# A change to a kernel

A Trainium2 kernel in Tile. Each change is traced through the code before it is run; then its result is given, and at the end why.

## The inputs

From the reference program:

~~~python
D_MODEL = 1024
BATCH = 1
SEQ = 512
DEPTH = 2
DEC_BATCH = 1
DEC_SEQ = 256
PAST_LEN = 128
N_EVEN = (DEPTH + 1) // 2
N_ODD = DEPTH // 2
NORM_EPS = 1e-6
ROPE_THETA = 10000.0
CHUNK = 128
SSD_HEADS = 16
SSD_HEAD_DIM = 64
SSD_WIDTH = SSD_HEADS * SSD_HEAD_DIM
SSD_GROUPS = 2
SSD_HPG = SSD_HEADS // SSD_GROUPS
SSD_STATE = 128
SSD_CONV = 5
SSD_CONV_CH = SSD_WIDTH + 2 * SSD_GROUPS * SSD_STATE
RET_HEADS = 8
RET_QK_DIM = 64
RET_V_DIM = 128
RET_QK_WIDTH = RET_HEADS * RET_QK_DIM
RET_V_WIDTH = RET_HEADS * RET_V_DIM
EV_SPLITS = (SSD_WIDTH, SSD_CONV_CH, 2 * SSD_HEADS, RET_QK_WIDTH, RET_QK_WIDTH, RET_V_WIDTH, RET_V_WIDTH)
EV_PROJ = sum(EV_SPLITS)
EV_MIX = SSD_WIDTH + RET_V_WIDTH
ATT_HEADS = 16
ATT_HEAD_DIM = 64
ATT_WIDTH = ATT_HEADS * ATT_HEAD_DIM
DILATED_PATTERNS = ((128, 1), (512, 4), (2048, 16))
GMLP_GROUPS = 8
GMLP_GROUP_DIM = 64
GMLP_WIDTH = GMLP_GROUPS * GMLP_GROUP_DIM
GMLP_CHUNK = 128
OD_PROJ = sum(OD_SPLITS)
FFN_HIDDEN = 4 * D_MODEL
~~~

The reference program's inputs, by name, type and shape:

~~~text
x_prompt: float32 [1, 512, 1024]
x_sample: float32 [1, 256, 1024]
norm_mix_pre: float32 [2, 1024]
norm_mix_post: float32 [2, 1024]
norm_ffn_pre: float32 [2, 1024]
norm_ffn_post: float32 [2, 1024]
ffn_w1: float32 [2, 1024, 4096]
ffn_w2: float32 [2, 4096, 1024]
ev_in_proj: float32 [1, 1024, 5664]
ev_conv_w: float32 [1, 5, 1536]
ev_conv_b: float32 [1, 1536]
ssd_dt_bias: float32 [1, 2, 16]
ssd_a_log: float32 [1, 2, 16]
ssd_d: float32 [1, 16]
ssd_norm_w: float32 [1, 1024]
ret_decay: float32 [1, 2, 8]
ret_gn_w: float32 [1, 1024]
ev_out_proj: float32 [1, 2048, 1024]
od_in_proj: float32 [1, 1024, 4096]
gmlp_norm_w: float32 [1, 512]
gmlp_ws: float32 [1, 8, 128, 128]
gmlp_bs: float32 [1, 8, 128]
od_out_proj: float32 [1, 1536, 1024]
~~~

## The kernel

This version passes the check below. Parts that the changes do not touch are left out, as marked.

~~~python
import math
from contextlib import ExitStack
from functools import partial
from itertools import chain, islice
import numpy as np
import concourse.bass as bass
import concourse.tile as tile
from concourse import mybir
F32 = mybir.dt.float32
F32R = mybir.dt.float32r
I32 = mybir.dt.int32
AF = mybir.ActivationFunctionType
ALU = mybir.AluOpType
PSUM = bass.MemoryType.PSUM
NP, NS = 512, 256
NT = NP + NS
SEQN = (NP, NS)
SEQ0 = (0, NP)
BLOCKS = ((0, 0, 256), (0, 256, 256), (1, 0, 256))
WHOLE = ((0, 0, 512), (1, 0, 256))
CH = 128
NKT = 8
EPS = 1e-6
NEG = -1.0e30
WP = 300
FT = 1
FTL = 36
FT2 = 6
# ... lines 29 to 34 left out
class Trunk:
    def __init__(self, ctx, tc, I, outs):
        self.tc, self.nc, self.I, self.outs, self.ctx = tc, tc.nc, I, outs, ctx
    def defer(self, n, f):
        self.late.append([n, f])
    def tick(self):
        for i in self.late:
            i[0] -= 1
        while self.late and self.late[0][0] <= 0:
            self.late.pop(0)[1]()
    def settle(self):
        while self.late:
            self.late.pop(0)[1]()
# ... lines 48 to 53 stand in the diff
        self.ps = ctx.enter_context(tc.tile_pool(name="ps", bufs=1, space=PSUM))
        nc.scalar.preload_act_table_set("natural_log_exp_and_others")
        self.pv = self.cp.tile([128, PV_COLS], F32, name="pv")
        self.ident = self.cp.tile([128, 128], F32, name="ident")
# ... lines 58 to 64 stand in the diff
        return self.ps.tile([128, 512], F32, tag="m", name="mps", bufs=3)
    def tps(self):
        return self.ps.tile([128, 512], F32, tag="t", name="tps", bufs=2)
    def g0(self, name, dt=F32):
        return self.hp.tile([128, 512], dt, tag="g0", name=name, bufs=5)
    def g1(self, name, dt=F32):
        return self.hp.tile([128, 256], dt, tag="g1", name=name, bufs=7)
    def gs(self, s, name, dt=F32):
        return (self.g0, self.g1)[s](name, dt)
    def nw(self, kind, layer, k):
        c = PV_NORM + (kind * 2 + layer) * 8 + k
        return self.pv[:, c:c + 1]
    def wsplit(self, src, shape):
        nc = self.nc
        raw = self.wp.tile([128, 1024], F32, tag="raw", name="raw", bufs=3)
        hi = self.wp.tile([128, 1024], F32R, tag="whi", name="whi", bufs=4)
        lo = self.wp.tile([128, 1024], F32R, tag="wlo", name="wlo", bufs=4)
        nc.sync.dma_start(out=raw, in_=src)
        p = self.tc.cur_priority
        self.tc.cur_priority = max(p - WP, 0)
        nc.scalar.activation(out=hi, in_=raw, func=AF.Copy)
        nc.vector.tensor_tensor(out=lo, in0=raw, in1=hi, op=ALU.subtract)
# ... lines 87 to 94 stand in the diff
        for i, b in enumerate(BLOCKS):
            if i == 1:
                pre.rest()
            if lead:
                yield from lead(b)
            for w, evac in zip(ws, evacs):
                yield from self.dense_a(w, pre.h, b, evac)
    def dense_a(self, w, h, b, evac):
        nc = self.nc
        hi, lo = w
        s, c0, n = b
# ... lines 106 to 108 left out
        for k in range(NKT):
            nc.tensor.matmul(o, lhsT=hi[:, k, :], rhs=hh[k][:, sl], start=k == 0, stop=False)
            nc.tensor.matmul(o, lhsT=hi[:, k, :], rhs=hl[k][:, sl], start=False, stop=False)
            nc.tensor.matmul(o, lhsT=lo[:, k, :], rhs=hh[k][:, sl], start=False, stop=k == NKT - 1)
            if k % 2 and k < NKT - 1:
                self.tick()
                yield
        evac(s, o, c0, n)
        self.tick()
        yield
    def unit_b(self, src, h, evac):
        w = [self.wsplit(src[j], (4, 256)) for j in range(2)]
        for c in range(6):
            yield from self.dense_b(w, h, c, evac)
    def units_b(self, srcs, pre, evacs):
        ws = [[self.wsplit(src[j], (4, 256)) for j in range(2)] for src in srcs]
        for i, b in enumerate(BLOCKS):
            if i == 1:
                pre.rest()
            for w, evac in zip(ws, evacs):
                for c in (2 * i, 2 * i + 1):
                    yield from self.dense_b(w, pre.h, c, evac)
    def dense_b(self, w, h, c, evac):
        nc = self.nc
        s, cs = (0, c) if c < 4 else (1, c - 4)
        hh, hl = h[s]
        sl = slice(cs * CH, cs * CH + CH)
        ps = self.dps()
# ... lines 137 to 148 left out
    def quarter(self, src, hid, acc, first, after=None, w0=None):
        nc = self.nc
        def part(s, c0, n, m, w):
            hi, lo = w
            hh, hl = hid[s]
            o = self.dps()[:, 0:n]
            ms = slice((m % 2) * 128, (m % 2) * 128 + 128)
            sl = slice(c0, c0 + n)
            for k in range(4):
                nc.tensor.matmul(o, lhsT=hi[:, k, ms], rhs=hh[k][:, sl], start=k == 0, stop=False)
                nc.tensor.matmul(o, lhsT=hi[:, k, ms], rhs=hl[k][:, sl], start=False, stop=False)
                nc.tensor.matmul(o, lhsT=lo[:, k, ms], rhs=hh[k][:, sl], start=False, stop=k == 3)
                if k == 1:
                    self.tick()
                    yield
            if first:
                nc.scalar.activation(out=acc[s][m][:, sl], in_=o, func=AF.Copy)
            else:
                with self.tc.high_priority():
                    nc.vector.tensor_tensor(out=acc[s][m][:, sl], in0=acc[s][m][:, sl], in1=o, op=ALU.add)
            self.tick()
            yield
        if after is None:
            for j in range(4):
                w = w0 if j == 0 and w0 else self.wsplit(src[j], (4, 256))
                for m in (2 * j, 2 * j + 1):
                    for b in WHOLE:
                        yield from part(*b, m, w)
        else:
            ws = [self.wsplit(src[j], (4, 256)) for j in range(4)]
            for i, b in enumerate(BLOCKS):
                st = after.begin()
                for m in range(8):
                    run(part(*b, m, ws[m // 2]))
                    after.step(b, st, m)
                    if m == (EM if after.prek else EL) and i > 0:
                        last()
                last = partial(after.end, b, st)
            after.finish(last)
    def new_acc(self):
        return [[self.hp.tile([128, SEQN[s]], F32, tag=f"a{s}", name=f"acc{s}", bufs=8) for _ in range(8)]
                for s in range(2)]
    def rsqrt(self, a, n):
        nc = self.nc
        y = self.cp.tile([128, 8], F32, tag="rsq_y", name="rsq_y", bufs=3)[:, 0:n]
        u = self.cp.tile([128, 8], F32, tag="rsq_u", name="rsq_u", bufs=2)[:, 0:n]
# ... lines 195 to 197 left out
        for _ in range(3):
# ... lines 199 to 206 left out
    def rstd(self, sqs, n, y=None, eps=None):
        nc = self.nc
        ps = self.tps()[:, 0:n]
        for i, sq in enumerate(sqs):
            if i > 0 and i == len(sqs) - 1 and eps is not None:
                self.spread(eps, n // CH, ps, add=True, end=False)
            nc.tensor.matmul(ps, lhsT=self.ones, rhs=sq, start=i == 0, stop=i == len(sqs) - 1 and (eps is None or i > 0))
        if len(sqs) == 1 and eps is not None:
            self.spread(eps, n // CH, ps, add=True)
# ... lines 216 to 229 stand in the diff
        self.nc.vector.tensor_scalar(out=dg, in0=self.ident, scalar1=r, scalar2=None, op0=ALU.mult)
        return dg
    def spread(self, r, n, ps, add=False, end=True):
        nc = self.nc
        for j in range(n):
            nc.tensor.matmul(ps[:, j * CH:(j + 1) * CH], lhsT=self.ones, rhs=self.diag(r[:, j:j + 1]), start=not add, stop=not add or end and j == n - 1)
    def new_h(self):
        return [[[], []], [[], []]]
def run(steps):
    for _ in steps:
        pass
def weave(steps, fill, per):
    due = 0.0
    for _ in steps:
        due += per
        while due >= 1:
            due -= 1
            next(fill, None)
def zip_steps(a, b):
    while True:
        live = False
# ... lines 251 to 259 left out
def by_seq(t):
    return [[[x[:, SEQ0[s]:SEQ0[s] + SEQN[s]] for x in part] for part in t] for s in range(2)]
class PreNorm:
    def __init__(self, T, kind, layer):
        self.T, self.kind, self.layer = T, kind, layer
        self.rest = lambda: None
        self.done = set()
        self.first = kind == layer == 0
        self.hw = [[T.hp.tile([128, NT], F32R, tag="h", name="h", bufs=16) for _ in range(8)] for _ in range(2)]
        self.h = by_seq(self.hw)
        self.rb = [T.cp.tile([128, SEQN[s]], F32, tag=f"rb{s}", name=f"rb{s}", bufs=1) for s in range(2)]
        self.rc = [T.cp.tile([128, 4], F32, tag=f"rc{s}", name=f"rc{s}", bufs=2) for s in range(2)]
    def tile(self, b, k, x):
        s, c0, n = b
# ... lines 274 to 281 stand in the diff
        late = not self.first
        sqs = []
        for k in range(8):
            if k % 2 == 0:
                pair = T.g0("psq")
            sq = pair[:, 256 * (k % 2):256 * (k % 2) + 256]
            if self.first and s == 0 and k % 2 == 0:
                nc.gpsimd.tensor_tensor(out=sq, in0=xs[k], in1=xs[k], op=ALU.mult)
            else:
                nc.scalar.activation(out=sq, in_=xs[k], func=AF.Square)
            if k == 0 or not late and k % 2 == 0:
                sqs.append(sq)
            else:
                eng = nc.gpsimd if late or k % 4 == 1 else nc.vector
                eng.tensor_tensor(out=sqs[-1], in0=sqs[-1], in1=sq, op=ALU.add)
        T.defer(FT if self.first else FTL, partial(self.sums, b, sqs))
    def need(self, b):
        while b not in self.done:
            self.T.late.pop(0)[1]()
    def sums(self, b, sqs):
# ... lines 302 to 319 stand in the diff
        ps = T.tps()
        for j in range(n // CH):
            nc.tensor.matmul(ps[:, j:j + 1], lhsT=self.rb[s][:, c0 + j * CH:c0 + (j + 1) * CH], rhs=T.ident[:, 0:1],
                             start=True, stop=True)
        nc.vector.tensor_copy(self.rc[s][:, c0 // CH:(c0 + n) // CH], ps[:, 0:n // CH])
        self.done.add(b)
class PostNorm:
    def __init__(self, T, acc, post, xsrc, pre, xdst, eps=None):
# ... lines 328 to 333 stand in the diff
            self.pre.xs = self.acc
        return []
# ... lines 336 to 348 stand in the diff
        xr = []
        for k in range(0, NKT, 2):
            t = T.g0("xr")
            nc.sync.dma_start(out=t.rearrange("p (k t) -> p k t", k=2),
                              in_=self.xsrc[k:k + 2, :, tok].rearrange("k p t -> p k t"))
            xr += [t[:, 0:256], t[:, 256:512]]
        r = T.rstd(st, n, eps=None if self.eps is None else self.eps[s][:, c0 // CH:(c0 + n) // CH])
        xs = [self.acc[s][k][:, c0:c0 + n] for k in range(NKT)]
        def scale(k):
# ... lines 358 to 366 stand in the diff
                scale(k)
                add(k, nc.vector if k in (3, 5, 7) else nc.gpsimd)
        else:
            for k in range(NKT):
                scale(k)
# ... lines 372 to 384 stand in the diff
class Strassen:
    def __init__(self, T, pool, pre, xs, layer, hidD):
        self.T, self.nc, self.pool, self.pre, self.xs, self.hidD = T, T.nc, pool, pre, xs, hidD
        self.src = T.I[f"f1_{layer}"]
    def first(self, n):
        T, nc = self.T, self.nc
        ws = []
        p = T.tc.cur_priority
        T.tc.cur_priority = max(p - WP0, 0)
        for i in range(n):
            raw = T.wp.tile([128, 1024], F32, tag="raw", name="raw", bufs=3)
            nc.sync.dma_start(out=raw, in_=self.src[i])
            hi, lo = (self.slot()[:, 0:1024] for _ in range(2))
            nc.scalar.activation(out=hi, in_=raw, func=AF.Copy)
            nc.vector.tensor_tensor(out=lo, in0=raw, in1=hi, op=ALU.subtract)
            ws.append([t.rearrange("p (a b) -> p a b", b=128) for t in (hi, lo)])
        T.tc.cur_priority = p
        return ws
    def slot(self):
        return self.pool.tile([128, 4 * HF], F32R, tag="ht", name="ht", bufs=8)
    def blocks(self):
        T, nc, pre = self.T, self.nc, self.pre
        neg = T.cp.tile([128, 8], F32, tag="rsq_y", name="negw", bufs=3)[:, 0:4]
        c = PV_NORM + (pre.kind * 2 + pre.layer) * 8
        nc.vector.tensor_scalar(out=neg, in0=T.pv[:, c:c + 4], scalar1=-1.0, scalar2=None, op0=ALU.mult)
        self.t = [[], []]
        x0, x1 = self.xs
        for k in range(4):
            hi, lo = (self.slot().rearrange("p (i t) -> p i t", i=4) for _ in range(2))
            self.t[0].append(hi)
            self.t[1].append(lo)
# ... lines 416 to 434 left out
    def weights(self, u):
        T, nc = self.T, self.nc
        raw = [T.wp.tile([128, 1024], F32, tag="raw", name="raw", bufs=3) for _ in range(2)]
        s12, s34 = (self.pool.tile([128, 1024], F32, tag="sw", name="sw", bufs=3) for _ in range(2))
        for i in range(2):
            nc.sync.dma_start(out=raw[i], in_=self.src[2 * u + i])
        a11, a12, a21, a22 = raw[0][:, 0:512], raw[0][:, 512:1024], raw[1][:, 0:512], raw[1][:, 512:1024]
        s1, s2, s3, s4 = s12[:, 0:512], s12[:, 512:1024], s34[:, 0:512], s34[:, 512:1024]
        p = T.tc.cur_priority
        T.tc.cur_priority = max(p - WP, 0)
        w = {}
        def split(x, names):
            n = x.shape[1]
            hi, lo = (T.wp.tile([128, 1024], F32R, tag=t, name=t, bufs=4)[:, 0:n] for t in ("whi", "wlo"))
            nc.scalar.activation(out=hi, in_=x, func=AF.Copy)
            nc.vector.tensor_tensor(out=lo, in0=x, in1=hi, op=ALU.subtract)
            for j, name in enumerate(names):
                w[name] = [t[:, 512 * j:512 * j + 512].rearrange("p (k c) -> p k c", k=4) for t in (hi, lo)]
        tt = nc.gpsimd.tensor_tensor
        split(raw[0], ("11", "12"))
        tt(out=s1, in0=a21, in1=a22, op=ALU.add)
        tt(out=s2, in0=s1, in1=a11, op=ALU.subtract)
        split(s12, ("s1", "s2"))
        tt(out=s3, in0=a11, in1=a21, op=ALU.subtract)
        tt(out=s4, in0=a12, in1=s2, op=ALU.subtract)
        split(s34, ("s3", "s4"))
        split(a22, ("22",))
        T.tc.cur_priority = p
        return w
    def product(self, w, b, o, first, last):
        nc = self.nc
        if isinstance(b, int):
            hh, hl = ([t[:, b - 1] for t in part] for part in self.t)
        else:
            k0, sl = (0 if b[0] == "1" else 4), (slice(0, HF) if b[1] == "1" else slice(HF, NT))
            hh, hl = ([t[:, sl] for t in part[k0:k0 + 4]] for part in self.pre.hw)
        hi, lo = w
        for k in range(4):
# ... lines 473 to 475 left out
            nc.tensor.matmul(o, lhsT=lo[:, k, :], rhs=hh[k], start=False, stop=last and k == 3, **f)
    def put(self, m, half, c, psum=False, act=False):
        T, nc = self.T, self.nc
        o = T.hp.tile([128, 512], F32, tag="a0", name="hc", bufs=8)[:, 0:HF]
        if act:
            with T.tc.high_priority():
                nc.scalar.activation(out=o, in_=c, func=AF.Relu)
            nc.scalar.activation(out=o, in_=o, func=AF.Square)
        else:
            nc.vector.scalar_tensor_tensor(out=o, in0=c, scalar=0.0, in1=c, op0=ALU.max, op1=ALU.mult)
# ... lines 486 to 492 stand in the diff
        def add(out, ps, x):
            with hp():
                nc.vector.tensor_tensor(out=out, in0=x, in1=ps, op=ALU.add)
        def copy(ps):
            p = g()
            with hp():
                nc.scalar.activation(out=p, in_=ps, func=AF.Copy)
# ... lines 500 to 549 left out
class StrassenK:
    def __init__(self, T, pool, layer, hidD, acc):
        self.T, self.nc, self.pool, self.layer, self.hidD, self.acc = T, T.nc, pool, layer, hidD, acc
# ... lines 553 to 556 left out
        T, nc, pool = self.T, self.nc, self.pool
# ... lines 558 to 585 left out
        T, nc = self.T, self.nc
        p = T.tc.cur_priority
        T.tc.cur_priority = max(p - WP, 0)
# ... lines 589 to 598 left out
        T.tc.cur_priority = p
    def weights(self, j):
        T, nc = self.T, self.nc
        raw = [T.wp.tile([128, 1024], F32, tag="raw", name="raw", bufs=3) for _ in range(2)]
        s12, s34 = (self.pool.tile([128, 1024], F32, tag="sw", name="sw", bufs=3) for _ in range(2))
        for g, r in zip(self.gs, raw):
            nc.sync.dma_start(out=r, in_=T.I[f"f2_{self.layer}"][g][j])
        v = [r.rearrange("p (k m c) -> p m k c", k=4, m=2) for r in raw]
        a11, a21, a12, a22 = v[0][:, 0], v[0][:, 1], v[1][:, 0], v[1][:, 1]
        s1, s2, s3, s4 = (s[:, 512 * i:512 * i + 512].rearrange("p (k c) -> p k c", k=4) for s in (s12, s34) for i in range(2))
        p = T.tc.cur_priority
        T.tc.cur_priority = max(p - WP, 0)
        w = {}
        def parts(n):
            return [T.wp.tile([128, 1024], F32R, tag=t, name=t, bufs=4)[:, 0:n] for t in ("whi", "wlo")]
        def split(x, hi, lo):
            nc.scalar.activation(out=hi, in_=x, func=AF.Copy)
            nc.vector.tensor_tensor(out=lo, in0=x, in1=hi, op=ALU.subtract)
        def split_sums(x, names):
            pl = parts(1024)
            split(x, *pl)
            for i, name in enumerate(names):
                w[name] = [t[:, 512 * i:512 * i + 512].rearrange("p (k c) -> p k c", k=4) for t in pl]
        tt = nc.gpsimd.tensor_tensor
        tt(out=s1, in0=a21, in1=a22, op=ALU.add)
        tt(out=s2, in0=s1, in1=a11, op=ALU.subtract)
        split_sums(s12, ("s1", "s2"))
        tt(out=s3, in0=a11, in1=a21, op=ALU.subtract)
        tt(out=s4, in0=a12, in1=s2, op=ALU.subtract)
        pl = parts(1024)
        split(raw[1], *pl)
        for m, name in enumerate(("12", "22")):
            w[name] = [t.rearrange("p (k m c) -> p m k c", k=4, m=2)[:, m] for t in pl]
        split_sums(s34, ("s3", "s4"))
        w["11"] = [t.rearrange("p (k c) -> p k c", k=4) for t in parts(512)]
        split(a11, *w["11"])
        T.tc.cur_priority = p
        return w
# ... lines 637 to 645 left out
        hi, lo = w
# ... lines 647 to 654 left out
    def group(self, gs, last):
        T, nc = self.T, self.nc
# ... lines 657 to 659 left out
        hp = T.tc.high_priority
        for j in range(4):
# ... lines 662 to 709 left out
                pr(w["22"], 4, W, False, True)
                add(W, 1, 0)
                V = d()
                pr(w["s1"], 1, V, True, True)
                add(V, 1, 1)
                add(V, 0, 1)
            if last:
# ... lines 717 to 723 stand in the diff
    with tc.tile_pool(name=f"ffn{layer}", bufs=1) as pool:
        hidD = tc.dram_tile([8, 4, 128, NT], F32, name=f"hidD{layer}")
        S = Strassen(T, pool, pre, pre.xs, layer, hidD)
        def evac(s, o, c0, n, m):
            gt = T.g0 if n == 512 else T.g1
            r = gt("fr")
            with tc.high_priority():
                nc.scalar.activation(out=r, in_=o, func=AF.Relu)
                nc.scalar.activation(out=r, in_=r, func=AF.Square)
            nc.sync.dma_start(out=hidD[m // 4, m % 4][:, SEQ0[s] + c0:SEQ0[s] + c0 + n], in_=r)
        srcs = [S.src[m] for m in range(NSTD)]
        evacs = [partial(evac, m=m) for m in range(NSTD)]
        run(T.units_a(S.first(4), pre, evacs))
# ... lines 737 to 743 stand in the diff
        acc = T.new_acc()
        pn = PostNorm(T, acc, (3, layer), xsrc, nxt, xdst, pre.rc)
        K = StrassenK(T, pool, layer, hidD, acc)
        pairs = [g for g in GROUPS if isinstance(g, tuple)]
        for i, g in enumerate(GROUPS):
            if isinstance(g, tuple):
# ... lines 750 to 763 stand in the diff
HD = 8
DF = 12
SR0 = 1.9
SR1 = 2.2
RR0 = 3.6
RR1 = 2.4
def softplus(T, pool, v, n, tag):
# ... lines 771 to 787 left out
class Even:
    def __init__(self, T, pool, pre):
        self.T, self.nc, self.pool, self.h, self.rb, self.rc, self.pre = T, T.nc, pool, pre.h, pre.rb, pre.rc, pre
        tc, nc, I = T.tc, T.nc, T.I
        self.acsD = tc.dram_tile([2, 6, 16, 128], F32, name="acsD")
        self.zd = tc.dram_tile([2, 4, 128, NT], F32, name="zd")
        self.retD = tc.dram_tile([2, 6, 128, 1536], F32, name="retD")
        self.mixD = tc.dram_tile([4, 4, 128, NT], F32, name="mixD0")
        self.cc, self.raw = {}, {}
# ... lines 797 to 807 left out
    def s0(self, name):
        return self.pool.tile([128, 512], F32, tag="s0", name=name, bufs=4)
    def proj_dt(self, b, w):
        T, nc = self.T, self.nc
        s, c0, n = b
# ... lines 813 to 830 left out
        T, nc, pool, I = self.T, self.nc, self.pool, self.T.I
        ps = self.dtp
# ... lines 833 to 855 left out
    def dt_sums(self):
        T, nc, pool, I, la = self.T, self.nc, self.pool, self.T.I, self.la
# ... lines 858 to 862 left out
        self.bias = pool.tile([128, 192], F32, tag="dt_bias", name="bias", bufs=1)
# ... lines 864 to 873 left out
        T, nc, pool, I, acs = self.T, self.nc, self.pool, self.T.I, self.acs
# ... lines 875 to 881 left out
    def conv(self, s, o, c0, n, ch, out):
        nc = self.nc
        if c0 == 0:
            raw = self.raw[s, ch] = self.pool.tile([128, SEQN[s] + 4], F32, tag=f"cr{s}", name="raw", bufs=3 if s == 0 else 2)
            nc.gpsimd.memset(raw[:, 0:2], 0.0)
            nc.gpsimd.memset(raw[:, SEQN[s] + 2:SEQN[s] + 4], 0.0)
        raw = self.raw[s, ch]
# ... lines 889 to 906 left out
    def ssd_proj(self, g, first=None):
        T, nc, pool, I = self.T, self.nc, self.pool, self.T.I
        base = 10 * g
        xtok = [pool.tile([128, 512], F32, tag="xtok", name="xtok", bufs=7) for _ in range(6)]
# ... lines 911 to 926 left out
        srcs = [I["evA"][base + i] for i in (4, 5, 0, 1, 2, 3)]
        evacs = [partial(evac_bc, i=0), partial(evac_bc, i=1)] + [partial(evac_x, k=k) for k in range(4)]
        if g == 0:
            yield from T.units_a(first[1:], self.pre, evacs[0:3], partial(self.proj_dt, w=first[0]))
            self.dt_tables()
            srcs, evacs = srcs[3:], evacs[3:]
        self.x = xtok, btok, bc
        for src, evac in zip(srcs, evacs):
            yield from T.unit_a(src, self.h, evac)
    def gates(self, g):
        T, nc, I = self.T, self.nc, self.T.I
        for k in range(4):
            def evac(s, o, c0, n, k=k):
# ... lines 940 to 951 left out
        T, nc = self.T, self.nc
        xw = self.pool.tile([128, 512], F32, tag="xtok", name="xw", bufs=7)
# ... lines 954 to 957 left out
        ps = T.mps()
        nc.tensor.matmul(ps, lhsT=btok[c], rhs=xw, start=True, stop=True)
# ... lines 960 to 966 left out
    def back_states(self, g):
        xtok, btok, bc = self.x
        self.hb = {}
        for c1, c0 in ((3, 0), (5, 4)):
            for c in range(c1, c0, -1):
                self.hb[c - 1] = self.pool.tile([128, 512], F32, tag="hb", name="hb", bufs=4)
                self.state_in(1, c, g, xtok, btok, self.hb.get(c) if c < c1 else None, self.hb[c - 1])
                yield
    def ssd(self, g):
        T, nc, pool = self.T, self.nc, self.pool
        xtok, btok, bc = self.x
        half = spread = iter(())
        hf = parts = None
        for c in range(-1, 6):
            n, old = c + 1, parts
            if n < 6:
                s, last = (0, 3) if n < 4 else (1, 5)
# ... lines 984 to 1019 left out
            sq = self.s0("gsq")
# ... lines 1021 to 1026 left out
    def ssd_decay(self, g, c, q, hs, ct, cb):
        T, nc = self.T, self.nc
# ... lines 1029 to 1031 left out
        es, cs = [], []
        for d in range(2):
# ... lines 1034 to 1044 left out
            nc.gpsimd.affine_select(out=v3(r), in_=v3(r), pattern=[[0, 4], [sg, 128]], compare_op=ALU.is_ge,
                                    fill=NEG, base=0, channel_multiplier=-sg)
# ... lines 1047 to 1060 left out
        T, nc = self.T, self.nc
# ... lines 1062 to 1065 left out
        a = T.cp.tile([128, 8], F32, tag="rsq_a", name="rsq_a", bufs=2)[:, 0:1]
# ... lines 1067 to 1084 left out
        T, nc, pool, I = self.T, self.nc, self.pool, self.T.I
# ... lines 1086 to 1102 left out
    def ret_decay(self, g):
        T, nc, pool, I, lg = self.T, self.nc, self.pool, self.T.I, self.lg
# ... lines 1105 to 1107 left out
        for h in range(4 * g, 4 * g + 4):
            sl = slice(128 * (h % 4), 128 * (h % 4) + 128)
            e = self.g(1, name="de")
            for d in range(2):
                es = e[:, 128 * d:128 * d + 128]
                nc.scalar.activation(out=es, in_=dist[:, 128 * d:128 * d + 128], func=AF.Exp,
                                     scale=lg[:, 8 * d + h:8 * d + h + 1])
# ... lines 1115 to 1117 left out
    def ret_proj(self, g):
        T, nc, pool, I = self.T, self.nc, self.pool, self.T.I
        def store(c, off, t):
            nc.sync.dma_start(out=self.retD[g, c][:, off:off + 256], in_=t)
        def rc(c):
            return self.rc[0][:, c:c + 1] if c < 4 else self.rc[1][:, c - 4:c - 3]
        for i in range(2):
            def evac(c, o, i=i):
# ... lines 1126 to 1128 left out
                cp = 32 * (c % 4)
# ... lines 1130 to 1140 left out
        for i in range(2):
            def evac(c, o, i=i):
# ... lines 1143 to 1147 left out
        for i in range(2):
            def evac(c, o, i=i):
# ... lines 1150 to 1165 left out
        T, nc, pool = self.T, self.nc, self.pool
        def load(c, off, n):
            t = pool.tile([128, n], F32, **(dict(tag="hb", bufs=4) if off < 1024 else dict(tag="bc0", bufs=3)), name="rl")
# ... lines 1169 to 1173 left out
            ri = {c: pool.tile([128, 512], F32, tag="xtok", name="ri", bufs=7) for c in range(c0, c1 + 1)}
# ... lines 1175 to 1203 left out
    def ret_chunk(self, g, s, c, c0, c1, ri, load, half, out):
        T, nc, pool = self.T, self.nc, self.pool
# ... lines 1206 to 1225 left out
        st = self.g(0, name="sct")
        for i in range(2):
            ev = "p (a b l) -> p a b l"
            nc.vector.tensor_tensor(
                out=st.rearrange(ev, a=2, b=2)[:, :, i], in0=self.dm.rearrange(ev, a=2, b=2)[:, :, i],
# ... lines 1231 to 1234 left out
        for h in range(4):
            hs = slice(128 * h, 128 * h + 128)
            nc.tensor.matmul(y[:, hs], lhsT=st[:, hs], rhs=v[:, hs], start=True, stop=False)
            nc.tensor.matmul(y[:, hs], lhsT=qst[rows, hs], rhs=ri[rows, hs], start=False, stop=True)
        ys = pool.tile([128, 512], F32, tag="xtok", name="ys", bufs=7)
        nc.scalar.activation(out=ys, in_=y, func=AF.Copy)
        out += [ys, st, qst, sg]
        yield
    def ret_norm(self, g, s, j, ys, yn, yt, sg):
        T, nc = self.T, self.nc
        mv = T.cp.tile([128, 4, 2], F32, tag="mv", name="mv", bufs=2)
        for h in range(4):
            bs = T.cp.tile([128, 6], F32, tag="bs", name="bs", bufs=4)
            nc.vector.bn_stats(out=bs, in_=ys[:, 128 * h:128 * h + 128])
            nc.vector.bn_aggr(out=mv[:, h], in_=bs)
        a = T.cp.tile([128, 8], F32, tag="rsq_a", name="rsq_a", bufs=2)[:, 0:4]
        nc.vector.tensor_scalar(out=a, in0=mv[:, :, 1], scalar1=EPS, scalar2=None, op0=ALU.add)
        rs = T.rsqrt(a, 4)
        for h in range(4):
            hs = slice(128 * h, 128 * h + 128)
            nc.vector.tensor_scalar(out=yn[:, hs], in0=ys[:, hs], scalar1=mv[:, h, 0:1], scalar2=rs[:, h:h + 1],
                                    op0=ALU.subtract, op1=ALU.mult)
        nc.vector.tensor_tensor(out=yn, in0=yn, in1=sg, op=ALU.mult)
        pt = T.tps()
        for i in range(4):
            nc.tensor.transpose(pt[:, 128 * i:128 * i + 128], yn[:, 128 * i:128 * i + 128], T.ident)
        for i in range(4):
            w = PV_GN + 4 * g + i
            self.last = nc.scalar.activation(out=yt[:, 128 * i:128 * i + 128], in_=pt[:, 128 * i:128 * i + 128],
# ... lines 1264 to 1272 stand in the diff
        n = SEQN[s]
        for k0 in range(0, 4, per):
            raw = T.wp.tile([128, 1024], F32, tag="raw", name="raw", bufs=3)
            nc.sync.dma_start(out=raw.rearrange("p (k t) -> p k t", k=per),
# ... lines 1277 to 1287 stand in the diff
        pre = PreNorm(T, 0, 0)
        def load(b):
            s, c0, n = b
            xs = []
            for k in range(0, NKT, 2):
                t = T.hp.tile([128, 512], F32, tag="a0", name="x", bufs=8)
                nc.sync.dma_start(
                    out=t.rearrange("p (k t) -> p k t", k=2),
                    in_=I["xT"][k:k + 2, :, SEQ0[s] + c0:SEQ0[s] + c0 + n].rearrange("k p t -> p k t"))
                xs += [t[:, 0:256], t[:, 256:512]]
            for k in range(NKT):
                pre.tile(b, k, xs[k])
            return xs
        def unit(i):
            return T.wsplit(I["evA"][i], (8, 128))
        x0 = load(BLOCKS[0])
        wdt = T.wp.tile([128, 1024], F32, tag="raw", name="wdt", bufs=3)[:, 0:256]
# ... lines 1305 to 1307 left out
        T.sum4 = T.cp.tile([128, 128], F32, tag="diag", name="sum4", bufs=2)[:, 0:32]
        nc.sync.dma_start(out=T.sum4, in_=I["cc"][:, 900:932])
        x1 = load(BLOCKS[1])
        pre.stats(BLOCKS[0], x0)
        first.append(unit(5))
        pre.stats(BLOCKS[1], x1)
        first.append(unit(0))
        def rest():
            pre.stats(BLOCKS[2], load(BLOCKS[2]))
        pre.rest = rest
        E = Even(T, pool, pre)
        run(E.ssd_proj(0, first))
        T.ctx.enter_context(tc.manual_schedule(engines={mybir.EngineType.PE}))
        acc = []
        def out(k):
            if not acc:
                acc.extend(T.new_acc())
            w = T.wsplit(I["evO"][k][0], (4, 256))
            yield from T.quarter(I["evO"][k], mix_load(T, E.mixD, k), acc, k == 0, w0=w)
        fill = E.gates(0)
        for _ in range(13): next(fill)
        weave(E.back_states(0), fill, 4)
        run(fill)
        fill = chain(E.gates(1), E.ret_proj(0), E.ret_proj(1))
        weave(E.ssd(0), fill, SR0)
        run(E.ssd_proj(1))
        for _ in range(13):
            next(fill)
        weave(chain(E.back_states(1), E.ssd(1)), fill, SR1)
        E.ret_tables()
        E.ret_decay(0)
        weave(E.ret(0), fill, RR0)
        run(fill)
        E.ret_decay(1)
        fill = chain(out(0), out(1), out(2))
        weave(E.ret(1), fill, RR1)
        run(fill)
# ... lines 1345 to 1351 stand in the diff
AR = .6
VR = 2
VR2 = 1
PL = 2
LAG = 2
OR = .7
V0 = 16
VR0 = 1.4
class Odd:
    def __init__(self, T, pool, pre):
        self.T, self.nc, self.pool, self.h, self.rb, self.rc, self.pre = T, T.nc, pool, pre.h, pre.rb, pre.rc, pre
        tc, nc, I = T.tc, T.nc, T.I
        self.qkD = [tc.dram_tile([4, 2, 256, NT], F32, name=f"qkD{i}") for i in range(2)]
        self.mixD = tc.dram_tile([3, 4, 128, NT], F32, name="mixD1")
# ... lines 1366 to 1369 left out
    def rcol(self, c):
        return self.rc[0][:, c:c + 1] if c < 4 else self.rc[1][:, c - 4:c - 3]
    def angles(self):
        nc, I = self.nc, self.T.I
# ... lines 1374 to 1376 left out
        for s in range(2):
            n = SEQN[s]
            for i, lst in ((0, self.cos), (1, self.sin)):
                t = self.pool.tile([128, n], F32, tag=f"ang{i}{s}", name="ang", bufs=1)
                nc.sync.dma_start(out=t, in_=I["c1"][:, 512 * i:512 * i + n])
                nc.vector.tensor_tensor(out=t, in0=t, in1=self.rb[s], op=ALU.mult)
                lst.append(t)
    def gate_proj(self):
        T, nc, pool, I = self.T, self.nc, self.pool, self.T.I
# ... lines 1386 to 1399 left out
    def gate(self):
        T, nc, pool, I, u, vn = self.T, self.nc, self.pool, self.T.I, self.u, self.vn
# ... lines 1402 to 1423 left out
        for c in range(6):
            st = T.cp.tile([128, 6], F32, tag="bs", name="bs", bufs=4)
# ... lines 1426 to 1428 left out
            a = T.cp.tile([128, 8], F32, tag="rsq_a", name="rsq_a", bufs=2)[:, 0:1]
# ... lines 1430 to 1442 left out
        T, nc, I = self.T, self.nc, self.T.I
# ... lines 1444 to 1467 left out
    def v_proj(self, hg):
        T, nc, pool, I = self.T, self.nc, self.pool, self.T.I
        vs = self.vs[hg] = [pool.tile([128, 512], F32R, tag="v", name="vv", bufs=8) for _ in range(6)]
        def evac(c, o):
# ... lines 1472 to 1478 left out
    def stack(self, s, i, hg, h, parts):
        n = SEQN[s]
        t = self.pool.tile([128, n], F32R, tag=f"st{s}", name="stk", bufs=6)
        raw = t.bitcast(F32)
        for e in range(2):
            src = self.qkD[i][hg, parts[e]].rearrange("(d h) t -> h d t", h=4)[h]
# ... lines 1485 to 1496 left out
        T, nc = self.T, self.nc
# ... lines 1498 to 1514 left out
    def product(self, hg, h, s, p):
        T, nc, pool = self.T, self.nc, self.pool
# ... lines 1517 to 1520 left out
        at = self.att[s]
# ... lines 1522 to 1544 left out
        if h % 2 == 1:
            k = 2 * hg + h // 2
            nc.sync.dma_start(out=self.mixD[1 + k // 4, k % 4][:, SEQ0[s]:SEQ0[s] + n], in_=at)
        yield
def odd_layer(T, pre):
    tc, nc, I = T.tc, T.nc, T.I
    with tc.tile_pool(name="p1", bufs=7) as pool:
        O = Odd(T, pool, pre)
        run(O.gate_proj())
        T.settle()
        O.angles()
        acc = []
        def out(k):
            if not acc:
                acc.extend(T.new_acc())
            w = T.wsplit(I["odO"][k][0], (4, 256))
            yield from T.quarter(I["odO"][k], mix_load(T, O.mixD, k), acc, k == 0, w0=w)
        fill = O.qk_proj(0)
        weave(O.gate(), fill, GR)
        run(fill)
        for hg in range(4):
            vfill = O.v_proj(hg)
            if hg == 0:
                run(islice(vfill, V0))
            else:
                weave(O.halves.pop(0), vfill, VR)
            weave(O.attend(hg, True), vfill, VR2 if hg else VR0)
            run(vfill)
            fill = O.qk_proj(hg + 1) if hg < 3 else chain(out(0), out(1))
            r = AR if hg < 3 else OR
            weave(O.attend(hg, False), fill, r)
            if hg < 3:
                run(fill)
        while O.halves:
# ... lines 1579 to 1585 stand in the diff
        T = Trunk(ctx, tc, I, y)
        T.setup()
        pre = even_layer(T)
        pre = ffn(T, 0, pre, T.xa, (0, 1), T.xb)
        pre = odd_layer(T, pre)
        ffn(T, 1, pre, T.xc, None, y)
def cols_a(w):
    return np.ascontiguousarray(w.reshape(8, 128, -1, 128).transpose(2, 1, 0, 3)).reshape(-1, 128, 1024)
# ... lines 1594 to 1614 left out
def layout(x_prompt, x_sample, norm_mix_pre, norm_mix_post, norm_ffn_pre, norm_ffn_post, ffn_w1, ffn_w2,
# ... lines 1616 to 1618 left out
    d["xT"] = np.ascontiguousarray(np.concatenate([x_prompt[0], x_sample[0]], 0).T.reshape(8, 128, NT))
# ... lines 1620 to 1627 left out
    z, xs, b, c, dt = w[:, 0:1024], w[:, 1024:2048], w[:, 2048:2304], w[:, 2304:2560], w[:, 2560:2592]
# ... lines 1629 to 1665 left out
~~~

## The check

Each version is built for the chip and then run in the instruction-level simulator with its race detector on. The run must end, and the outputs must be finite and agree with the reference within bounds. A version can fail by a data race, a semaphore race, a deadlock, NaN or inf, wrong values, a read of memory that it has not written, or a refusal by the build. The simulator fills memory that was never written with NaN and refuses most reads of bytes that still belong to an earlier tile. Tile gives a tile its slot at its first write; tiles of one tag take their slots in the order in which the code first writes them, while other ready work may be reordered; a deadlock over slots is found when the kernel is built.

## Change 1, to the kernel above

~~~diff
--- before.py
+++ after.py
@@ -48,6 +48,7 @@
     def setup(self):
         tc, nc, ctx, I = self.tc, self.nc, self.ctx, self.I
         self.late = []
+        self.tail = []
         self.cp = ctx.enter_context(tc.tile_pool(name="cp", bufs=1))
         self.wp = ctx.enter_context(tc.tile_pool(name="wp", bufs=1))
         self.hp = ctx.enter_context(tc.tile_pool(name="hp", bufs=1))
@@ -58,7 +59,12 @@
         self.ones = self.cp.tile([128, 128], F32, name="ones")
         nc.sync.dma_start(out=self.pv, in_=I["pv"])
         nc.vector.memset(self.ones, 1.0)
+        self.eps = self.cp.tile([128, 1], F32, name="eps")
+        nc.vector.memset(self.eps, EPS)
         self.xa, self.xb, self.xc = (tc.dram_tile([NKT, 128, NT], F32, name=f"x{i}") for i in "abc")
+    def behind(self, ctx):
+        for i in self.tail:
+            ctx.enter_context(self.tc.issue_after(i.ins))
     def dps(self):
         return self.ps.tile([128, 512], F32, tag="d", name="dps", bufs=3)
     def mps(self):
@@ -87,8 +93,11 @@
         self.tc.cur_priority = p
         b = shape[1]
         return (hi.rearrange("p (a b) -> p a b", b=b), lo.rearrange("p (a b) -> p a b", b=b))
-    def unit_a(self, src, h, evac):
-        w = self.wsplit(src, (8, 128))
+    def unit_a(self, src, h, evac, behind=False):
+        with ExitStack() as ctx:
+            if behind:
+                self.behind(ctx)
+            w = self.wsplit(src, (8, 128))
         for b in WHOLE:
             yield from self.dense_a(w, h, b, evac)
     def units_a(self, ws, pre, evacs, lead=None):
@@ -216,14 +225,14 @@
         u = self.cp.tile([128, 256], F32, tag="rstd0", name="rstd", bufs=2)[:, 0:n]
         y0 = self.cp.tile([128, 256], F32, tag="rstd1", name="rstd", bufs=1)[:, 0:n]
         y = u if y is None else y
+        e = EPS if eps is None else 0.0
         with self.tc.high_priority():
-            nc.vector.tensor_scalar(out=u, in0=ps, scalar1=1.0 / 1024, scalar2=EPS if eps is None else 0.0,
-                                    op0=ALU.mult, op1=ALU.add)
-            nc.scalar.activation(out=y0, in_=u, func=AF.Ln)
+            nc.scalar.activation(out=y0, in_=ps, func=AF.Ln, scale=1.0 / 1024, bias=self.eps if eps is None else 0.0)
             nc.scalar.activation(out=y0, in_=y0, func=AF.Exp, scale=-0.5)
-            nc.vector.scalar_tensor_tensor(out=u, in0=u, scalar=-0.5, in1=y0, op0=ALU.mult, op1=ALU.mult)
-            nc.vector.tensor_tensor(out=u, in0=u, in1=y0, op=ALU.mult)
-            nc.vector.scalar_tensor_tensor(out=y, in0=u, scalar=1.5, in1=y0, op0=ALU.add, op1=ALU.mult)
+            nc.scalar.activation(out=u, in_=y0, func=AF.Square, scale=math.sqrt(0.5 / 1024))
+            nc.scalar.activation(out=y0, in_=y0, func=AF.Copy, scale=-1.0)
+            nc.vector.scalar_tensor_tensor(out=u, in0=ps, scalar=1024 * e, in1=u, op0=ALU.add, op1=ALU.mult)
+            nc.vector.scalar_tensor_tensor(out=y, in0=u, scalar=-1.5, in1=y0, op0=ALU.add, op1=ALU.mult)
         return y
     def diag(self, r):
         dg = self.cp.tile([128, 128], F32, tag="diag", name="diag", bufs=2)
@@ -274,8 +283,8 @@
         nc = self.T.nc
         w = self.T.nw(self.kind, self.layer, k)
         hi, lo = self.h[s][0][k][:, c0:c0 + n], self.h[s][1][k][:, c0:c0 + n]
-        nc.scalar.activation(out=hi, in_=x, func=AF.Copy, scale=w)
-        nc.vector.scalar_tensor_tensor(out=lo, in0=x, scalar=w, in1=hi, op0=ALU.mult, op1=ALU.subtract)
+        return (nc.scalar.activation(out=hi, in_=x, func=AF.Copy, scale=w),
+                nc.vector.scalar_tensor_tensor(out=lo, in0=x, scalar=w, in1=hi, op0=ALU.mult, op1=ALU.subtract))
     def stats(self, b, xs):
         s, c0, n = b
         T, nc = self.T, self.T.nc
@@ -302,18 +311,32 @@
         s, c0, n = b
         T, nc = self.T, self.T.nc
         cs = slice(c0 // CH, (c0 + n) // CH)
-        if self.kind == 2:
+        T.rstd(sqs, n, self.rb[s][:, c0:c0 + n])
+        T.defer(FT2, partial(self.by_token, b))
+    def eps_sums(self, xD):
+        T, nc = self.T, self.T.nc
+        tot = [T.g0("et"), T.g1("et")]
+        for k in range(NKT):
+            x = T.wp.tile([128, 1024], F32, tag="raw", name="ex", bufs=3)[:, 0:NT]
+            nc.sync.dma_start(out=x, in_=xD[k])
+            for s in range(2):
+                xs = x[:, SEQ0[s]:SEQ0[s] + SEQN[s]]
+                nc.scalar.activation(out=xs if k else tot[s], in_=xs, func=AF.Square)
+                if k:
+                    nc.gpsimd.tensor_tensor(out=tot[s], in0=tot[s], in1=xs, op=ALU.add)
+            yield
+        yield
+        yield
+        for s in range(2):
             ps = T.tps()
-            for j in range(n // CH):
-                for i, sq in enumerate(sqs):
-                    nc.tensor.matmul(ps[:, j:j + 1], lhsT=sq[:, j * CH:(j + 1) * CH], rhs=T.ones[:, 0:1], start=i == 0,
-                                     stop=i == len(sqs) - 1)
-            v = T.cp.tile([128, 8], F32, tag="rsq_a", name="rsq_a", bufs=2)[:, 0:n // CH]
-            nc.vector.tensor_scalar(out=v, in0=ps[:, 0:n // CH], scalar1=1.0 / 1024, scalar2=EPS, op0=ALU.mult, op1=ALU.add)
-            nc.vector.scalar_tensor_tensor(out=self.rc[s][:, cs], in0=v, scalar=1024 * EPS, in1=v, op0=ALU.mult, op1=ALU.mult)
-        else:
-            T.rstd(sqs, n, self.rb[s][:, c0:c0 + n])
-            T.defer(FT2, partial(self.by_token, b))
+            n = SEQN[s] // CH
+            for j in range(n):
+                nc.tensor.matmul(ps[:, j:j + 1], lhsT=tot[s][:, j * CH:(j + 1) * CH], rhs=T.ones[:, 0:1], start=True,
+                                 stop=True)
+            v = T.cp.tile([128, 8], F32, tag="rsq_a", name="rsq_a", bufs=2)[:, 0:n]
+            nc.vector.tensor_scalar(out=v, in0=ps[:, 0:n], scalar1=1.0 / 1024, scalar2=EPS, op0=ALU.mult, op1=ALU.add)
+            nc.vector.scalar_tensor_tensor(out=self.rc[s][:, 0:n], in0=v, scalar=1024 * EPS, in1=v, op0=ALU.mult, op1=ALU.mult)
+        yield
     def by_token(self, b):
         s, c0, n = b
         T, nc = self.T, self.T.nc
@@ -328,6 +351,7 @@
         self.T, self.acc, self.post, self.xsrc, self.xdst = T, acc, post, xsrc, xdst
         self.pre = None
         self.prek, self.eps = pre, eps
+        self.put_off = []
     def begin(self):
         if self.prek is not None and self.pre is None:
             self.pre = PreNorm(self.T, *self.prek)
@@ -336,13 +360,18 @@
     def step(self, b, st, m):
         s, c0, n = b
         nc = self.T.nc
-        sq = self.T.cp.tile([128, 256], F32, tag="sq", name="sq", bufs=3)
+        sq = self.T.cp.tile([128, 256], F32, tag="sq", name="sq", bufs=5)
         nc.scalar.activation(out=sq, in_=self.acc[s][m][:, c0:c0 + n], func=AF.Square)
         if m == 0 or m > (6 if self.prek else 5) and b == BLOCKS[-1]:
             st.append(sq)
         else:
             nc.gpsimd.tensor_tensor(out=st[0], in0=st[0], in1=sq, op=ALU.add)
     def end(self, b, st):
+        with ExitStack() as ctx:
+            if b != BLOCKS[0]:
+                self.T.behind(ctx)
+            self.end_block(b, st)
+    def end_block(self, b, st):
         s, c0, n = b
         T, nc = self.T, self.T.nc
         tok = slice(SEQ0[s] + c0, SEQ0[s] + c0 + n)
@@ -358,9 +387,11 @@
             nc.vector.scalar_tensor_tensor(out=xs[k], in0=xs[k], scalar=T.nw(*self.post, k), in1=r,
                                            op0=ALU.mult, op1=ALU.mult)
         def add(k, eng):
-            eng.tensor_tensor(out=xs[k], in0=xs[k], in1=xr[k], op=ALU.add)
+            last = eng.tensor_tensor(out=xs[k], in0=xs[k], in1=xr[k], op=ALU.add)
+            if eng is nc.gpsimd:
+                self.pool_add = last
             if self.pre is not None:
-                self.pre.tile(b, k, xs[k])
+                T.tail = [self.pool_add, *self.pre.tile(b, k, xs[k])]
             nc.sync.dma_start(out=self.xdst[k][:, tok], in_=xs[k])
         if self.pre is None and b == BLOCKS[-1]:
             for k in range(NKT):
@@ -372,13 +403,17 @@
             for k in range(NKT):
                 own = k in (3, 5, 7) or self.pre is None and k == 1
                 add(k, nc.vector if own else nc.gpsimd)
+        if self.prek is not None and self.prek[0] == 0:
+            self.put_off.append(partial(self.pre.stats, b, xs))
+    def finish(self, last):
+        def rest():
+            last()
+            for f in self.put_off:
+                f()
         if self.pre is not None:
-            self.pre.stats(b, xs)
-    def finish(self, last):
-        if self.pre is not None:
-            self.pre.rest = last
+            self.pre.rest = rest
         else:
-            last()
+            rest()
 HF = NT // 2
 NSTD = 6
 WP0 = 900
@@ -486,7 +521,10 @@
         nc.sync.dma_start(out=self.hidD[m // 4, m % 4][:, HF * half:HF * half + HF], in_=o)
     def pair(self, u, edge):
         T, nc = self.T, self.nc
-        w = self.weights(u)
+        with ExitStack() as ctx:
+            if u == NSTD // 2:
+                T.behind(ctx)
+            w = self.weights(u)
         g = lambda: T.g0("sg")[:, 0:HF]
         hp = T.tc.high_priority
         m0, m1 = 2 * u, 2 * u + 1
@@ -717,7 +755,8 @@
                 for m, half in ((1, 0), (0, 1), (1, 1)):
                     for a, c in self.blocks(2 * j + m, half):
                         nc.gpsimd.tensor_tensor(out=a, in0=a, in1=u2[:, c], op=ALU.add)
-GROUPS = (0, (1, 2), 3, (4, 5), 6, 7)
+GROUPS = (0, (6, 7), 1, (2, 3), 4, 5)
+EQ = 4
 PR = 0.28
 def ffn(T, layer, pre, xsrc, nxt, xdst):
     tc, nc = T.tc, T.nc
@@ -737,7 +776,7 @@
         T.settle()
         fill = S.blocks()
         for m in range(4, NSTD):
-            weave(T.unit_a(srcs[m], pre.h, evacs[m]), fill, 0.5)
+            weave(T.unit_a(srcs[m], pre.h, evacs[m], True), fill, 0.5)
         run(fill)
         for u in range(NSTD // 2, 16):
             S.pair(u, u in (NSTD // 2, 15))
@@ -750,14 +789,20 @@
                 K.prep_last()
                 K.group(g, g == pairs[-1])
                 continue
-            hid = mix_load(T, hidD, g, WP)
-            steps = T.quarter(T.I[f"f2_{layer}"][g], hid, acc, g == 0, pn if g == 7 else None)
-            if g < 7 and isinstance(GROUPS[i + 1], tuple):
+            place = None
+            if i == len(GROUPS) - 1:
+                t = [S.slot() for _ in range(4)]
+                place = by_seq([[x[:, NT * e:NT * e + NT] for x in t] for e in range(2)])
+            hid = mix_load(T, hidD, g, WP, place)
+            end = i == len(GROUPS) - 1
+            steps = T.quarter(T.I[f"f2_{layer}"][g], hid, acc, g == 0, pn if end else None)
+            fill, per = iter(()), PR
+            if not end and isinstance(GROUPS[i + 1], tuple):
                 fill = K.prep(GROUPS[i + 1])
-                weave(steps, fill, PR)
-                run(fill)
-            else:
-                run(steps)
+            elif g == EQ:
+                fill, per = pre.eps_sums(xsrc), 0.4
+            weave(steps, fill, per)
+            run(fill)
     return pn.pre
 DT1 = 14
 DT2 = 6
@@ -1264,9 +1309,10 @@
                                              func=AF.Copy, scale=T.pv[:, w:w + 1])
         self.to_mix(2 + g, s, j, yt)
         yield
-def mix_load(T, mixD, q, early=0):
+def mix_load(T, mixD, q, early=0, place=None):
     nc = T.nc
-    hid = [[T.hp.tile([128, NT], F32R, tag="h", name="mh", bufs=16) for _ in range(4)] for _ in range(2)]
+    if place is None:
+        place = by_seq([[T.hp.tile([128, NT], F32R, tag="h", name="mh", bufs=16) for _ in range(4)] for _ in range(2)])
     p = T.tc.cur_priority
     T.tc.cur_priority = max(p - early, 0)
     for s, per in ((0, 2), (1, 4)):
@@ -1277,11 +1323,11 @@
                               in_=mixD[q, k0:k0 + per, :, SEQ0[s]:SEQ0[s] + n].rearrange("k p t -> p k t"))
             for k in range(per):
                 x = raw[:, k * n:(k + 1) * n]
-                hi, lo = (hid[i][k0 + k][:, SEQ0[s]:SEQ0[s] + n] for i in range(2))
+                hi, lo = (place[s][i][k0 + k] for i in range(2))
                 nc.scalar.activation(out=hi, in_=x, func=AF.Copy)
                 nc.vector.tensor_tensor(out=lo, in0=x, in1=hi, op=ALU.subtract)
     T.tc.cur_priority = p
-    return by_seq(hid)
+    return place
 def even_layer(T):
     tc, nc, I = T.tc, T.nc, T.I
     with tc.tile_pool(name="p0", bufs=7) as pool:
@@ -1345,7 +1391,10 @@
         with tc.issue_after(E.last.ins):
             nc.scalar.preload_act_table_set("natural_log_exp_and_others")
         pn = PostNorm(T, acc, (1, 0), I["xT"], (2, 0), T.xa)
-        run(T.quarter(I["evO"][3], mix_load(T, E.mixD, 3), acc, False, pn))
+        place = [[[pool.tile([128, 512], F32R, tag=t, name="mh", bufs=b) for _ in range(4)] for t, b in (("hb", 4), ("xtok", 7))],
+                 [[x[:, 256 * j:256 * j + 256] for x in t for j in range(2)]
+                  for t in ([pool.tile([128, 512], F32R, tag="s0", name="mh", bufs=4) for _ in range(2)] for _ in range(2))]]
+        run(T.quarter(I["evO"][3], mix_load(T, E.mixD, 3, place=place), acc, False, pn))
     return pn.pre
 PPB = 4
 GR = 2.67
@@ -1579,7 +1628,9 @@
             weave(O.halves.pop(0), fill, OR)
         run(fill)
         pn = PostNorm(T, acc, (1, 1), T.xb, (2, 1), T.xc)
-        run(T.quarter(I["odO"][2], mix_load(T, O.mixD, 2), acc, False, pn))
+        place = [[[pool.tile([128, 512], F32R, tag="v", name="mh", bufs=8) for _ in range(4)] for _ in range(2)],
+                 [[pool.tile([128, 256], F32R, tag=t, name="mh", bufs=b) for _ in range(4)] for t, b in (("st1", 6), ("pp1", 4))]]
+        run(T.quarter(I["odO"][2], mix_load(T, O.mixD, 2, place=place), acc, False, pn))
     return pn.pre
 def trunk(tc, I, y):
     with ExitStack() as ctx:
~~~

### Trace

1. Hunks, in order.
- `setup`: `self.tail = []` and a [128,1] tile `eps` set by a VectorE memset. `behind` enters `issue_after` for each tail instruction.
- `unit_a`: optional `behind` around `wsplit` (tags raw, whi, wlo).
- `rstd`: Ln now reads PSUM. Square and negate are on ScalarE, then two VectorE ops (tags rstd0, rstd1).
- `PreNorm.tile` returns its two instructions.
- `sums`: the kind 2 branch is gone. New `eps_sums` (tags g0, g1, raw, t, rsq_a) fills `rc`.
- `PostNorm`: `put_off`, sq bufs 3 to 5, `end`/`end_block`, tail recording, stats only for kind 0, new `rest`.
- `pair`: `behind` at u == 3.
- `GROUPS` reordered, `EQ = 4`; the last group's operands go in `ht` slots.
- `mix_load` takes `place`. Even uses hb, xtok and s0; Odd uses v, st1 and pp1.

2. `rstd` arithmetic. With S in `ps` and v = S/1024 + e, y0 = exp(-0.5 ln v). Square with scale sqrt(0.5/1024) gives u = y0²·0.5/1024. Then y0 becomes -y0, u = (S + 1024e)·u = 0.5·v·y0², and y = (u - 1.5)·(-y0) = y0(1.5 - 0.5·v·y0²). That is the old Newton step. With `eps` given, e = 0 and bias is 0.0, as the old scalar2 was. Both signs are right.

3. Legality in `rstd`. Each VectorE op has at most one PSUM input (`ps`), and the other is in SBUF. ScalarE may read PSUM and takes a [128,1] pointer bias. `self.eps` is memset in setup, before any use. Square, Ln, Exp and Copy are used elsewhere in the code. In-place y0 and u have identical patterns. ScalarE and VectorE both read the bank, but the Square and Exp chain through y0 and u orders those reads.

4. Who fills `rc` for kind 2 now? `eps_sums(xsrc)` runs at g == 4, since the next group, 5, is an int and the `elif` is reached. Input `xsrc` is T.xa or T.xc, which the preceding PostNorm writes for every k and token range. The rest for BLOCKS[2] runs in `units_a` at i == 1, well before. Trip k=0 writes tot[0] (512 wide) and tot[1] (256 wide). Trip k=3 squares x in place and adds on Pool. Trip k=7 does the same. Four matmuls write columns 0..3 for s=0, and two write columns 0..1 for s=1. Each is a single start/stop matmul, so clearing bits costs no partial sum. v·1024·EPS·v is the old formula.

5. Does it finish before its reader? Quarter g=4 yields 8·2·2 = 32 steps. At 0.4 that is 12 advances against 8+1+1+1 = 11 yields, and `run(fill)` finishes it in any case. `rc` has bufs=2, and the next PreNorm's columns take the other slot. Writer precedes reader.

6. Slots held by `eps_sums` in its loop over k: one of g0's 5, one of g1's 7, and one raw of 3 per k. The raw readers (Square, add) need nothing issued later, so raw slots come back to `wsplit`.

7. Does kind 2 still need `rb` or `done`? The old kind 2 branch wrote neither, so no FFN reader of them could exist in the passing code. `need` on kind 2 would never have ended before. Nothing is lost.

8. Kind 0, layer 1: stats for blocks 0, 1 and 2 now run in `rest`, at i == 1 of the units loop. `xs` are slices of `acc`, still holding x after `add`. Each stats keeps one psq pair until `sums`: three held of g0's 5, with two cycling. `last()` comes first, so its four xr tiles are traced before any psq, and they free after their adds. `T.late` gets three entries of 36, then by_token entries. `T.settle()` after `gate_proj` would drain any still left before `angles` reads `rb`.

9. Could `gate_proj` call `need` for block 0 before `rest`? `need` would then pop from an empty list and the build would stop. The evacuation lines of `gate_proj` are left out, so this cannot be decided. The 36-tick delay previously placed these sums inside `gate_proj` as well, and `settle` follows it. No printed line shows a call.

10. Tail edges. `add(0, nc.gpsimd)` sets `pool_add` before any tail is built: k=0 is on Pool in the loop that applies when `pre` exists. At k=7 the tail is [Pool add 6, ACT 7, DVE 7]. `behind` then constrains only later-traced instructions: end of block 1 behind block 0, end of block 2 behind block 1, and the FFN `wsplit` of m=4,5 and `weights(3)` behind block 2. Could a tail wait on something it holds back? The tail writes `h` tiles, whose slots free on earlier matmuls. With `place`, the last quarter's operands are not in `h`, so not even block 2's matmuls are needed. No cycle is visible. In the last FFN the tail is stale but already traced. `ExitStack` in `unit_a` closes before the first yield.

11. FFN `place`: `S.slot()` is 4·384 = 1536 columns. x[:, 0:768] and x[:, 768:1536] are hi and lo, and `by_seq` gives [s][part][k], as `place[s][i][k0 + k]` expects. Four of the 8 ht slots are used. The Strassen tiles end before `StrassenK`, and any K use ends with group (2, 3), before groups 4 and 5.

12. Even `place`: hb gives 4 tiles (bufs 4) and xtok 4 (bufs 7), 512 wide for s=0. s0 gives 2 per part, 4 in all (bufs 4), each cut into two 256 slices for s=1. Earlier holders (ret loads, ri, ys) belong to fully traced generators. All writes go out as F32R from ACT and DVE, as before. Block 2's matmuls run inside the `with pool`, and the later `rest` touches no tile of `pool`. Odd: v 8 of 8, st1 4 of 6, pp1 4 of 4. The declared pp1 width is unseen, but a tag takes the maximum.

13. `GROUPS`: 0, 6, 7, 1, 2, 3, 4, 5 covers all eight once. g == 0 is first and initialises acc. pairs[-1] is (2, 3), which takes the `last` folding, and plain accumulation follows as before. `weights` indexes f2 by `self.gs`. All hidD rows are written by `S.pair` before the loop.

14. Space: sq adds 2 KiB per partition and eps one small tile. The total cannot be formed from the printed lines.

15. sq use: block 2 holds st[0] plus up to two appended squares, with the next temporaries inside 5 slots. This is looser than 3.

16. Weighing. No certain fault is found. The riskiest new access is the late read of `acc` and `rb` through `put_off`; `T.settle()` before `O.angles()` closes its printed consumers. The unseen `gate_proj` and the SBUF total remain as residual risk. The forecast is that the version passes.

Verdict before the run: it passes the check (chance of passing: 77 in 100).

### Result

The version passed the check. It also gave the right result on a Trainium2 chip.

## Why change 1 passed

A near version deadlocked:

~~~text
DeadlockException: Deadlock detected!
Tile h_13501 (needed by I-13751, InstActivation from kernel.py::286) is waiting for a slot of tag 'h' (without tag= or offset=, a tile's tag is its name) of pool 'hp' (bufs=16); all of that tag's slots are held by h_13497, h_13498, h_13499, h_13500, h_13505, h_13506, h_13507, h_13508, mh_13443, mh_13444, mh_13445, mh_13446, mh_13447, mh_13448, mh_13449, mh_13450.
Tile whi_14079 (needed by I-14082, InstActivation from kernel.py::91) is waiting for a slot of tag 'whi' (without tag= or offset=, a tile's tag is its name) of pool 'wp' (bufs=4); all of that tag's slots are held by whi_13480, whi_13486, whi_13492, whi_14073.
[cut]
~~~

From that version to this one:

~~~diff
--- before.py
+++ after.py
@@ -790,5 +790,9 @@
                 K.group(g, g == pairs[-1])
                 continue
-            hid = mix_load(T, hidD, g, WP)
+            place = None
+            if i == len(GROUPS) - 1:
+                t = [S.slot() for _ in range(4)]
+                place = by_seq([[x[:, NT * e:NT * e + NT] for x in t] for e in range(2)])
+            hid = mix_load(T, hidD, g, WP, place)
             end = i == len(GROUPS) - 1
             steps = T.quarter(T.I[f"f2_{layer}"][g], hid, acc, g == 0, pn if end else None)
@@ -1306,7 +1310,8 @@
         self.to_mix(2 + g, s, j, yt)
         yield
-def mix_load(T, mixD, q, early=0):
+def mix_load(T, mixD, q, early=0, place=None):
     nc = T.nc
-    hid = [[T.hp.tile([128, NT], F32R, tag="h", name="mh", bufs=16) for _ in range(4)] for _ in range(2)]
+    if place is None:
+        place = by_seq([[T.hp.tile([128, NT], F32R, tag="h", name="mh", bufs=16) for _ in range(4)] for _ in range(2)])
     p = T.tc.cur_priority
     T.tc.cur_priority = max(p - early, 0)
@@ -1319,9 +1324,9 @@
             for k in range(per):
                 x = raw[:, k * n:(k + 1) * n]
-                hi, lo = (hid[i][k0 + k][:, SEQ0[s]:SEQ0[s] + n] for i in range(2))
+                hi, lo = (place[s][i][k0 + k] for i in range(2))
                 nc.scalar.activation(out=hi, in_=x, func=AF.Copy)
                 nc.vector.tensor_tensor(out=lo, in0=x, in1=hi, op=ALU.subtract)
     T.tc.cur_priority = p
-    return by_seq(hid)
+    return place
 def even_layer(T):
     tc, nc, I = T.tc, T.nc, T.I
@@ -1387,5 +1392,8 @@
             nc.scalar.preload_act_table_set("natural_log_exp_and_others")
         pn = PostNorm(T, acc, (1, 0), I["xT"], (2, 0), T.xa)
-        run(T.quarter(I["evO"][3], mix_load(T, E.mixD, 3), acc, False, pn))
+        place = [[[pool.tile([128, 512], F32R, tag=t, name="mh", bufs=b) for _ in range(4)] for t, b in (("hb", 4), ("xtok", 7))],
+                 [[x[:, 256 * j:256 * j + 256] for x in t for j in range(2)]
+                  for t in ([pool.tile([128, 512], F32R, tag="s0", name="mh", bufs=4) for _ in range(2)] for _ in range(2))]]
+        run(T.quarter(I["evO"][3], mix_load(T, E.mixD, 3, place=place), acc, False, pn))
     return pn.pre
 PPB = 4
@@ -1621,5 +1629,7 @@
         run(fill)
         pn = PostNorm(T, acc, (1, 1), T.xb, (2, 1), T.xc)
-        run(T.quarter(I["odO"][2], mix_load(T, O.mixD, 2), acc, False, pn))
+        place = [[[pool.tile([128, 512], F32R, tag="v", name="mh", bufs=8) for _ in range(4)] for _ in range(2)],
+                 [[pool.tile([128, 256], F32R, tag=t, name="mh", bufs=b) for _ in range(4)] for t, b in (("st1", 6), ("pp1", 4))]]
+        run(T.quarter(I["odO"][2], mix_load(T, O.mixD, 2, place=place), acc, False, pn))
     return pn.pre
 def trunk(tc, I, y):
~~~

The fragile place is the new ordering `with ExitStack() as ctx: if b != BLOCKS[0]: self.T.behind(ctx)` in `PostNorm.end`. The end of block 1 is traced inside block 2 of the last quarter, and its ACT, DVE and Pool work must follow block 0's tail, which ends with the k=7 writes of `h`.

In the near version that quarter's operands sat in tag `h`. The message shows it: the 16 slots are held by eight `mh` tiles, h_13497 to h_13500 and h_13505 to h_13508 (likely k=0 to 3 of both parts), and h_13501 (likely k=4) has none. The `mh` tiles are freed only by block 2's remaining matmuls. Likely those stand on PE behind block 1's `rstd` and `spread` matmuls, whose `diag` input waits behind the tail, so the circle closes. The message does not print that route. Three held `whi` tiles fit weights still needed.

`place` breaks the circle. The last quarter uses `ht`, or `hb`/`xtok`/`s0`, or `v`/`st1`/`pp1`, so `h` slots wait only on earlier matmuls. Before change 1, `mh` also sat in `h`, but no `issue_after` held block 1's end behind those writes. The rule, from the task text and the message: the builder finds slot cycles.

The trace in hindsight. The forecast was right. Step 10 decided it: "With `place`, the last quarter's operands are not in `h`" closes the circle that the near run shows, though it names no PE or `diag` link.

Step 7 is false in "would never have ended before": `self.T.late.pop(0)` on an empty list raises an error, as step 9 itself says.

Step 16 is false in "The riskiest new access is the late read of `acc` and `rb`": the near run shows the `h` slots under `behind` to be the risk, closed by `place`.

Step 13 is false in "All hidD rows are written by `S.pair` before the loop": rows m = 0 to 5 are written by `evac` in `ffn`, and `S.pair`, which starts at u = 3, writes m = 6 to 31. All rows are still written before the loop.

Steps 9, 11, 12 and 14 rested partly on left-out lines: `gate_proj`, K's use of `ht`, the earlier holders and the pp1 width, the space total. The pass settles these doubts for this build.

To carry over. When a change adds `issue_after` behind instructions that write freshly allotted tiles, list who holds the slots of that tag that those writes need and check that no such holder's last reader waits on the work held back.
